# A change to a kernel

A Trainium2 kernel in Tile. Each change is traced through the code before it is run; then its result is given, and at the end why.

## The inputs

From the reference program:

~~~python
D_MODEL = 1024
BATCH = 1
SEQ = 512
DEPTH = 1
CONV_WIDTH = 512
CONV_K = 31
HGRN_HEADS = 4
HGRN_DK = 128
HGRN_DV = 128
HGRN_KW = HGRN_HEADS * HGRN_DK
HGRN_VW = HGRN_HEADS * HGRN_DV
CHUNK = 64
MEM_LEN = 256
XA_HEADS = 4
XA_HEAD_DIM = D_MODEL // XA_HEADS
N_GROUPS = 4
EXPERTS_PER_GROUP = 8
N_EXPERTS = N_GROUPS * EXPERTS_PER_GROUP
TOP_K = 2
D_FF = 512
EPS = 1e-6
ROUTER_BIAS_SCALE = 0.01
_COLS = (CONV_WIDTH, CONV_WIDTH, HGRN_KW, HGRN_KW, HGRN_VW, HGRN_VW, D_MODEL, D_MODEL)
IN_COLS = sum(_COLS)
SPLITS = [sum(_COLS[:i]) for i in range(1, len(_COLS))]
kernel_name = 'hybrid_conv_hgrn2_xattn_hmoe_layer'
_drawn_inputs = setup_inputs
def setup_inputs(seed: int = 0) -> dict:
    key = jax.random.key(seed)
    ks = iter(jax.random.split(key, 32))
    def nrm(shape, fan_in):
        return jax.random.normal(next(ks), shape, jnp.float32) * (fan_in ** -0.5)
    def gain(shape):
        return 1.0 + 0.02 * jax.random.normal(next(ks), shape, jnp.float32)
    def small(shape, scale):
        return scale * jax.random.normal(next(ks), shape, jnp.float32)
    L = DEPTH
    return {
        'x': jax.random.normal(next(ks), (BATCH, SEQ, D_MODEL), jnp.float32),
        'mem': jax.random.normal(next(ks), (BATCH, MEM_LEN, D_MODEL), jnp.float32),
        'norm_mix_g': gain((L, D_MODEL)),
        'w_in': nrm((L, D_MODEL, IN_COLS), D_MODEL),
        'conv_w': nrm((L, CONV_K, CONV_WIDTH), CONV_K),
        'conv_b': small((L, CONV_WIDTH), 0.02),
        'conv_ln_g': gain((L, CONV_WIDTH)),
        'conv_ln_b': small((L, CONV_WIDTH), 0.02),
        'conv_w_out': nrm((L, CONV_WIDTH, D_MODEL), CONV_WIDTH),
        'hgrn_lb_logits': small((L + 1, HGRN_KW), 0.5),
        'hgrn_onorm_g': gain((L, HGRN_DV)),
        'hgrn_w_out': nrm((L, HGRN_VW, D_MODEL), HGRN_VW),
        'w_mix_out': nrm((L, D_MODEL, D_MODEL), D_MODEL),
        'norm_xa_g': gain((L, D_MODEL)),
        'norm_mem_g': gain((L, D_MODEL)),
        'xa_w_q': nrm((L, D_MODEL, D_MODEL), D_MODEL),
        'xa_w_k': nrm((L, D_MODEL, D_MODEL), D_MODEL),
        'xa_w_v': nrm((L, D_MODEL, D_MODEL), D_MODEL),
        'xa_w_o': nrm((L, D_MODEL, D_MODEL), D_MODEL),
        'norm_ffn_g': gain((L, D_MODEL)),
        'router_group_w': nrm((L, D_MODEL, N_GROUPS), D_MODEL),
        'router_group_b': small((L, N_GROUPS), ROUTER_BIAS_SCALE),
        'router_expert_w': nrm((L, D_MODEL, N_EXPERTS), D_MODEL),
        'router_expert_b': small((L, N_EXPERTS), ROUTER_BIAS_SCALE),
        'moe_w_gate': nrm((L, N_EXPERTS, D_MODEL, D_FF), D_MODEL),
        'moe_w_up': nrm((L, N_EXPERTS, D_MODEL, D_FF), D_MODEL),
        'moe_w_down': nrm((L, N_EXPERTS, D_FF, D_MODEL), D_FF),
        'final_norm_g': gain((D_MODEL,)),
    }
def setup_inputs(seed=0):
    import zlib
    import numpy as np
    out = dict(_drawn_inputs(seed))
    spreads = {}
    factors = {'norm_mix_g': 3.029,
     'conv_b': 2.827,
     'conv_ln_g': 12.345,
     'conv_ln_b': 14.28,
     'hgrn_onorm_g': 5.244,
     'norm_xa_g': 8.0,
     'norm_mem_g': 4.897,
     'router_group_b': 44.264,
     'router_expert_b': 38.504,
     'final_norm_g': 9.73,
     'norm_ffn_g': 8.0}
    for name, (base, spread) in spreads.items():
        noise = np.random.default_rng([zlib.crc32(name.encode()), seed]).standard_normal(out[name].shape)
        drawn = base * np.exp(spread * noise) if base else spread * noise
        out[name] = jnp.asarray(drawn.astype(out[name].dtype))
    for name, factor in factors.items():
        out[name] = (out[name] * factor).astype(out[name].dtype)
    return out
~~~

## The kernel

This version passes the check below. Parts that the changes do not touch are left out, as marked.

~~~python
from contextlib import ExitStack
import numpy as np
import concourse.bacc as bacc
import concourse.bass as bass
import concourse.tile as tile
from concourse import bass_utils, mybir
from concourse._compat import with_exitstack
from concourse.bass import ds
F32 = mybir.dt.float32
F32R = mybir.dt.float32r
BF16 = mybir.dt.bfloat16
I32 = mybir.dt.int32
U8 = mybir.dt.uint8
AF = mybir.ActivationFunctionType
OP = mybir.AluOpType
AX = mybir.AxisListType
PSUM = bass.MemoryType.PSUM
SP, ACT, DVE = mybir.EngineType.SP, mybir.EngineType.Activation, mybir.EngineType.DVE
EPS = 1e-6
BIG = 1e30
T = 512
D = 1024
NB = 4
CW = 512
NH = 4
TAPS = 31
MEM = 256
NE = 32
FF = 512
LEVELS = (64, 32, 16, 8, 4, 2, 1)
NST = 4
HEAVY = 4
MIDS = 10
NTL = 16
SLACK = 3000
LA = 16
class Meter:
    def __init__(self, engine, cost):
        self.engine, self.cost, self.clock = engine, cost, 0.0
    def __getattr__(self, name):
        f = getattr(self.engine, name)
        def call(*args, **kw):
            out = args[0] if args else kw["out"]
            self.clock += self.cost(out, kw)
            return f(*args, **kw)
        return call
def free_size(ap):
    return int(np.prod(ap.shape[1:]))
def dve_cost(out, kw):
    return 160 + 1.05 * free_size(out)
def act_cost(out, kw):
    return 200 + 0.72 * free_size(out)
def no_cost(out, kw):
    return 0
def pe_cost(out, kw):
    n = free_size(out)
    if kw.get("lhsT") is not None and kw["lhsT"].dtype == F32R:
        return 0.42 * n if n >= 256 else 213
    return 1.68 * n if kw.get("lhsT") is not None else 110
@with_exitstack
def tile_layer(ctx, tc, x, mem, norm_mix_g, w_in, conv_w, conv_b, conv_ln_g, conv_ln_b, conv_w_out,
# ... lines 62 to 68 left out
    V, S, G, PE = meters
    def dump(name, ap):
        if dbg and name in dbg:
            nc.sync.dma_start(out=dbg[name], in_=ap)
# ... lines 73 to 77 left out
    const = ctx.enter_context(tc.tile_pool(name="const", bufs=1))
    keep = ctx.enter_context(tc.tile_pool(name="keep", bufs=1))
    pool = ctx.enter_context(tc.tile_pool(name="pool", bufs=3))
    psum = ctx.enter_context(tc.tile_pool(name="psum", bufs=8, space=PSUM))
    ctx.enter_context(tc.manual_schedule())
    def unit(name, dt=F32):
        return pool.tile([128, 2048], dt, name=name, tag="u", bufs=16)
    def side(name):
        return pool.tile([128, 1024], F32, name=name, tag="x", bufs=2)
    def q4(name, dt=F32, tag="o"):
        return pool.tile([128, 1024], dt, name=name, tag=tag, bufs=4 if tag == "o" else 3)
    def bank(name):
        return psum.tile([128, 512], F32, name=name, tag="b")
    plan = []
    def plan_t(w, c0, ncols, nk):
        for c in range(c0, c0 + ncols, 256):
            for k in range(0, nk, 4):
                plan.append((w, k, 4, c, 256))
    def plan_n(w, c0, ncols):
        for c in range(c0, c0 + ncols, 512):
            for k in range(0, 8, 2):
                plan.append((w, k, 2, c, 512))
    raws, splits, used = [], [], [0]
    RAW, SPL, WIDE = 4, 3, 16
    extra = []
    def push_raw():
# ... lines 104 to 116 left out
        raw = pool.tile([128, 1024], F32, name="raw", tag="raw", bufs=2)
# ... lines 118 to 120 left out
    def push_split(lo_eng=None):
        i = len(splits)
        while len(raws) <= i:
            push_raw()
        nk = plan[i][2]
        hi, lo = q4("wh", F32R, "wh"), q4("wl", F32R, "wl")
        raw = raws[i][:, i % 2 * 1024:][:, :1024] if i < WIDE else raws[i]
        S.copy(out=hi, in_=raw)
        (lo_eng or (V if i < WIDE and i % 2 else G)).tensor_tensor(out=lo, in0=raw, in1=hi.bitcast(F32), op=OP.subtract)
        splits.append(tuple(t.rearrange("p (k c) -> p k c", k=nk) for t in (hi, lo)))
    def ahead(i, spl=SPL):
        while len(splits) < min(i + spl, len(plan)):
            push_split()
        while len(raws) < min(i + (RAW if i >= WIDE else RAW + 2), len(plan)):
            push_raw()
        if extra:
            extra.pop(0)()
    def chunk(spl=SPL):
        i = used[0]
        used[0] += 1
        ahead(i, spl)
        return splits[i]
    threads = []
    done = set()
    def now():
        return max(m.clock for m in meters[:2])
    def pump():
        t0 = meters[3].clock
        for m in meters[:2]:
            m.clock = max(m.clock, t0)
        for t in list(threads):
            while meters[0].clock < meters[3].clock + SLACK and t[1] <= meters[3].clock:
                if not step(t):
                    break
    def step(t):
        try:
            t[1] = next(t[0]) or 0
        except StopIteration:
            threads.remove(t)
            return False
        return t[1] >= 0
    def drain(t=None):
        while threads if t is None else t in threads:
            step(t or threads[0])
    def start_thread(gen):
        t = [gen, 0]
        threads.append(t)
        return t
    def until(name):
        while name not in done:
            yield -1
    def mm3(ps, a, b, start, stop):
        if len(b[0].shape) == 3:
            ps = ps.rearrange("p (b t) -> p b t", t=128)
        PE.matmul(ps, lhsT=a[0], rhs=b[0], start=start, stop=False)
        PE.matmul(ps, lhsT=a[0], rhs=b[1], start=False, stop=False)
        PE.matmul(ps, lhsT=a[1], rhs=b[0], start=False, stop=stop)
    def gemm_t(ncols, nk, act, n, evac, parts=1, mid=None):
        for c in range(0, ncols, 256):
# ... lines 180 to 194 left out
            if parts > 1:
                m = n // parts
                for q in range(parts):
# ... lines 198 to 204 left out
                    if mid and q < parts - 1:
                        mid()
    def gemm_n(act, blocks, evac, stagger=False, mid=None, after={}):
        pss = [bank("pn") for _ in range(blocks)]
        def part(j, w, b):
            for kk in range(2):
                k = 2 * j + kk
                mm3(pss[b], [t[:, b * 128:(b + 1) * 128] for t in act(k)], [t[:, kk, :] for t in w],
                    k == 0, k == 7)
# ... lines 214 to 249 left out
    xs = keep.tile([128, NB, D], F32, name="xs")
# ... lines 251 to 255 left out
    for _ in range(2):
# ... lines 257 to 260 left out
        extra.append(lambda b=b: nc.sync.dma_start(out=xs[:, b, :], in_=x[b * 128:(b + 1) * 128, :]))
# ... lines 262 to 264 left out
    def carve(n, dt=F32):
        a = ca[:, cat[0]:cat[0] + n]
        cat[0] += n
        assert cat[0] <= 1024
        return a
# ... lines 270 to 274 left out
    ident = const.tile([128, 128], F32, name="ident")
    G.affine_select(ident, ones, pattern=[[1, 128]], compare_op=OP.is_equal, fill=0.0, base=0,
                    channel_multiplier=-1)
    identr = const.tile([128, 128], F32R, name="identr")
    V.tensor_copy(out=identr, in_=ident)
    onesr = const.tile([128, 128], F32R, name="onesr")
    V.tensor_copy(out=onesr, in_=ones)
    st = const.tile([128, 96], F32, name="st")
    def rsqrt_steps(v, y, t):
        V.tensor_scalar(y.bitcast(I32), v.bitcast(I32), 1, None, op0=OP.arith_shift_right)
        yield
        V.tensor_scalar(y.bitcast(I32), y.bitcast(I32), -1.0, float(0x5F3759DF), op0=OP.mult, op1=OP.add)
        yield
        for _ in range(3):
            V.scalar_tensor_tensor(t, y, -0.5, v, op0=OP.mult, op1=OP.mult)
            yield
            V.tensor_tensor(out=t, in0=t, in1=y, op=OP.mult)
            yield
            V.scalar_tensor_tensor(y, t, 1.5, y, op0=OP.add, op1=OP.mult)
            yield
    def rsqrt(ssq, y, t, n):
        V.tensor_scalar(ssq, ssq, 1.0 / n, EPS, op0=OP.mult, op1=OP.add)
        for _ in rsqrt_steps(ssq, y, t):
            pass
# ... lines 299 to 317 left out
    def act_pair(name, dt=F32R):
        hi = [unit(name + "h", dt) for _ in range(2)]
        lo = [unit(name + "l", dt) for _ in range(2)]
        hv, lv = ([t.rearrange("p (k t) -> p k t", k=4) for t in s] for s in (hi, lo))
        return hv, lv
    def taker(pair):
        return lambda k: (pair[0][k // 4][:, k % 4, :], pair[1][k // 4][:, k % 4, :])
    def transposed(src, k0, dst_h, dst_l):
        ps = bank("px")
        for k in range(4):
            PE.transpose(ps[:, k * 128:(k + 1) * 128], src[:, (k0 + k) * 128:(k0 + k + 1) * 128], ident)
        pv = ps.rearrange("p (k t) -> p k t", k=4)
        S.copy(out=dst_h, in_=pv)
        V.tensor_tensor(out=dst_l, in0=pv, in1=dst_h.bitcast(F32), op=OP.subtract)
    memT = [unit("memT", F32R).rearrange("p (k t) -> p k t", k=8) for _ in range(2)]
    gmem = tmp[:, 1152:1160]
    pg = bank("pg")
# ... lines 335 to 352 left out
    def act_m(k):
        return memT[0][:, k, :], memT[1][:, k, :]
    vec_at, at, small = {}, 0, []
# ... lines 356 to 365 left out
    def vec(name, i, n=1):
        return vecs[:, vec_at[name] + i:vec_at[name] + i + n]
# ... lines 368 to 373 left out
    trib = const.tile([128, 128], BF16, name="trib")
    onesb = const.tile([128, 128], BF16, name="onesb")
    it1 = const.tile([128, 128], F32, name="it1")
    dn = const.tile([128, 4], F32, name="dn")
    e_row = const.tile([128, 32], F32, name="e_row")
    e_col = const.tile([128, 1], I32, name="e_col")
    kc = const.tile([64, 8], F32, name="kc")
    R2 = const.tile([64, 64], F32, name="R2")
    base = const.tile([64, 32], F32, name="base")
    wr = const.tile([128, 8, 36], F32, name="wr")
    br = const.tile([128, 36], F32, name="br")
    gfn = const.tile([128, 8], F32, name="gfn")
    Mb = const.tile([128, 4, 32], BF16, name="Mb")
    ids = const.tile([1, 32], I32, name="ids")
    cnts = const.tile([1, 32], F32, name="cnts")
    PCo = const.tile([128, 4, 64], F32, name="PCo")
    tli = const.tile([1, 2 * NTL + 1], I32, name="tli")
# ... lines 391 to 466 left out
    def ev_key(i, ps):
        if i == 0:
            first_key.append(ps)
            return
        if i == 1:
            pr = bank("pr")
            PE.matmul(pr[:, :256], lhsT=ones, rhs=diag, start=True, stop=True)
            V.tensor_copy(out=rmem, in_=pr[:, :256])
            V.tensor_tensor(out=keyT[:, 0, :], in0=first_key[0], in1=rmem, op=OP.mult)
        V.tensor_tensor(out=keyT[:, i, :], in0=ps, in1=rmem, op=OP.mult)
    def ev_val(b, ps):
        S.activation(valN[:, b, c * 512:(c + 1) * 512], ps, AF.Copy, scale=st[:, 66 + b:67 + b])
# ... lines 479 to 482 left out
    def u4(name, dt=F32):
        return unit(name, dt).rearrange("p (c t) -> p c t", c=4)
# ... lines 485 to 488 left out
    def ev_f(i, ps):
        S.activation(cum[:, i, :], ps, AF.Tanh, scale=0.5)
        V.tensor_scalar(kT[:, i, :], cum[:, i, :], fa[:, 4 + i:5 + i], fa[:, i:i + 1], op0=OP.mult, op1=OP.add)
        V.tensor_scalar(cum[:, i, :], cum[:, i, :], fa[:, i:i + 1], fa[:, 8 + i:9 + i], op0=OP.mult, op1=OP.add)
    gemm_t(512, 8, act_h, T, ev_f)
    def ev_silu2(dst, name):
        def ev(i, ps):
            S.activation(dst[:, i, :], ps, AF.Tanh, scale=0.5)
            V.scalar_tensor_tensor(dst[:, i, :], dst[:, i, :], 1.0, ps, op0=OP.add, op1=OP.mult)
            if i == 3:
                done.add(name)
        return ev
    state = {}
    ohl = []
    def hgrn_state():
        ST, qe, ke, elast = (state[n] for n in ("ST", "qe", "ke", "elast"))
        hs = q4("hs")[:, :512].rearrange("p (h v) -> p h v", h=4)
        oN = u4("oN")
        ssq, y, t = st[:, 16:32], st[:, 32:48], st[:, 48:64]
        sq = q4("sq")
        for b in range(NB):
            po = bank("po")
# ... lines 511 to 516 left out
            if b < NB - 1:
                pk = bank("pk")
                for h in range(NH):
                    PE.transpose(pk[:, h * 128:(h + 1) * 128], ke[:, h, b * 128:(b + 1) * 128], ident)
                kn = q4("kn")[:, :512]
                S.copy(out=kn, in_=pk)
                yield now()
# ... lines 524 to 527 left out
                if b == 0:
                    V.tensor_copy(out=hs, in_=pst.rearrange("p (h v) -> p h v", h=4))
                else:
                    for h in range(NH):
                        V.scalar_tensor_tensor(hs[:, h, :], hs[:, h, :], elast[:, h * 4 + b:h * 4 + b + 1],
# ... lines 533 to 552 left out
            V.scalar_tensor_tensor(gT[:, h, :], ps, vec("on", 0), gT[:, h, :], op0=OP.mult, op1=OP.mult)
# ... lines 554 to 557 left out
    def hgrn_scores():
# ... lines 559 to 563 left out
        ST = u4("ST")
        state["ST"] = ST
        G.memset(ST, 0.0)
        def scores(li, left, right, at):
            for b in range(NB):
# ... lines 569 to 573 left out
                if li == 7:
                    V.copy_predicated(ST[:, b, :].rearrange("p (h t) -> p h t", h=4),
                                      masks[:, li:li + 1, :].to_broadcast([128, 4, 128]),
                                      ps.rearrange("p (h t) -> p h t", h=4))
                else:
                    m = LEVELS[li]
                    to, mask, sc = (t.rearrange("p (n two m) -> p n two m", two=2, m=m)[:, :, 1, :]
# ... lines 581 to 586 left out
        for li, m in enumerate(LEVELS):
# ... lines 588 to 594 left out
            if prev is None:
                yield from until("q")
            else:
                yield from scores(li - 1, prev, prev, at)
            V.tensor_tensor(out=zv[:, :, 0, :], in0=zv[:, :, 0, :], in1=kv[:, :, 0, :], op=OP.mult)
# ... lines 600 to 607 left out
        elast = const.tile([128, 16], F32, name="elast")
# ... lines 609 to 624 left out
    def col_sum(pair, name):
        ps = bank(name)
        for c in range(4):
            for j in range(2):
                PE.matmul(ps, lhsT=onesr, rhs=pair[j][:, c, :], start=c + j == 0, stop=c == 3 and j == 1)
        return ps
    def conv():
        cv = u4("cv")
        chl.extend((u4("ch", F32R), u4("cl", F32R)))
        def split_col(src, c):
            S.copy(out=chl[0][:, c, :], in_=src[:, c, :])
            V.tensor_tensor(out=chl[1][:, c, :], in0=src[:, c, :], in1=chl[0][:, c, :].bitcast(F32), op=OP.subtract)
# ... lines 637 to 652 left out
        pmu = col_sum(chl, "pmu")
        mu = q4("mu")[:, :512]
        S.activation(mu, pmu, AF.Copy, scale=1.0 / CW)
        sq = u4("sq")
# ... lines 657 to 664 left out
        pvar = col_sum(chl, "pvar")
        ln = q4("ln")
        y, t = ln[:, :512], ln[:, 512:]
        v = mu
# ... lines 669 to 674 left out
        for _ in range(3):
# ... lines 676 to 693 left out
        def ev_cg(i, ps):
            S.activation(uT[:, 2 * c + i, :], ps, AF.Tanh, scale=0.5)
        def ev_ca(i, ps):
            V.scalar_tensor_tensor(uT[:, 2 * c + i, :], uT[:, 2 * c + i, :], 1.0, ps, op0=OP.add, op1=OP.mult)
            done.add(("u", 2 * c + i))
# ... lines 699 to 706 left out
    def ev_gate(i, ps):
        w, i = i // 8, i % 8
        if i % 4 == 0:
            gates[w][i // 4] = u4("gate")
        S.activation(gates[w][i // 4][:, i % 4, :], ps, AF.Tanh, scale=0.5)
    gemm_t(2 * D, 8, act_h, T, ev_gate)
    drain(t_sc)
    def ev_rec(i, ps):
        t = gates[1][i // 4][:, i % 4, :]
        V.scalar_tensor_tensor(t, t, 1.0, ps, op0=OP.add, op1=OP.mult)
# ... lines 717 to 719 left out
    def ev_conv(i, ps):
        t0, t1 = (gates[w][i // 4][:, i % 4, :] for w in range(2))
        V.scalar_tensor_tensor(t0, t0, 1.0, ps, op0=OP.add, op1=OP.mult)
        V.tensor_tensor(out=t0, in0=t0, in1=t1, op=OP.add)
        h, l = (mT[j][i // 4][:, i % 4, :] for j in range(2))
        S.copy(out=h, in_=t0)
        G.tensor_tensor(out=l, in0=t0, in1=h.bitcast(F32), op=OP.subtract)
    gemm_t(D, 4, lambda k: (chl[0][:, k, :], chl[1][:, k, :]), T, ev_conv)
    gxa = q4("gxa")
    nc.sync.dma_start(out=gxa, in_=norm_xa_g.to_broadcast([128, D]))
    h2T = [[unit("h2", F32R).rearrange("p (b k t) -> p b k t", b=4, k=4) for _ in range(2)] for _ in range(2)]
    def resid(b, c, ps, half, col):
        t = xs[:, b, c * 512:(c + 1) * 512]
        V.scalar_tensor_tensor(t, ps, half, t, op0=OP.mult, op1=OP.add)
        sq = q4("sq")
        S.activation(sq[:, :512], t, AF.Square, accum_out=st[:, col + 4 * c + b:col + 4 * c + b + 1])
    xg = [unit("xg").rearrange("p (b d) -> p b d", b=NB) for _ in range(2)]
    def gained(b, c, eng):
        eng.tensor_tensor(out=xg[c][:, b, :], in0=xs[:, b, c * 512:(c + 1) * 512], in1=gxa[:, c * 512:(c + 1) * 512],
                          op=OP.mult)
    def h2_piece(b, c):
        transposed(xg[c][:, b, :], 0, h2T[0][c][:, b], h2T[1][c][:, b])
    def h2_first():
        for b in range(NB):
            gained(b, 0, G)
        yield now() + 5000
        for b in range(NB):
            h2_piece(b, 0)
            yield now()
    gemm_n(taker(mT), NB, lambda b, ps: resid(b, 0, ps, 0.5, 64))
    start_thread(h2_first())
    def ev_mix(b, ps):
        resid(b, 1, ps, 0.5, 64)
        gained(b, 1, V)
        if b:
            h2_piece(b - 1, 1)
    KV = {}
    def split_kv(h):
        t = unit("kv", F32R).rearrange("p (i two m) -> p i two m", i=4, two=2)
        for i, src in ((0, keyT[:, h * 2:h * 2 + 2, :]), (2, valN[:, :, h * 256:(h + 1) * 256])):
            S.copy(out=t[:, i], in_=src)
            V.tensor_tensor(out=t[:, i + 1], in0=src, in1=t[:, i].bitcast(F32), op=OP.subtract)
        KV[h] = t
# ... lines 763 to 767 left out
    def rest_of_h2():
        h2_piece(3, 1)
        V.tensor_tensor(out=st[:, 64:68], in0=st[:, 64:68], in1=st[:, 68:72], op=OP.add)
        rsqrt(st[:, 64:68], rq, st[:, 72:76], D)
        V.tensor_scalar(nrq, rq, -1.0 / 16.0, None, op0=OP.mult)
        V.tensor_scalar(rq, rq, 1.0 / 16.0, None, op0=OP.mult)
    mx, sm = st[:, 0:16], st[:, 16:32]
    oT = act_pair("oT")
    def act_q(k):
        return [h2T[i][k // 4][:, :, k % 4, :] for i in range(2)]
    PT = {}
    def scores(h, q2):
        Ps = q4("P").rearrange("p (b m) -> p b m", b=4)
        for b2 in range(2):
            ps = bank("psc")
# ... lines 783 to 799 left out
    def probs_t(h, Ps):
        PT[h] = unit("PT", F32R).rearrange("p (i c t) -> p i c t", i=2, c=2)
        for mc in range(2):
            ps = bank("ppt")
            for b in range(NB):
                PE.transpose(ps[:, b * 128:(b + 1) * 128], Ps[:, b, mc * 128:(mc + 1) * 128], ident)
            S.copy(out=PT[h][:, 0, mc, :], in_=ps)
            V.tensor_tensor(out=PT[h][:, 1, mc, :], in0=ps, in1=PT[h][:, 0, mc, :].bitcast(F32), op=OP.subtract)
    def pv_out(h):
        for k in range(2):
            i = h * 2 + k
            ps = bank("pot")
            for mc in range(2):
                mm3(ps, [KV[h][:, 2 + j, mc, k * 128:(k + 1) * 128] for j in range(2)],
                    [PT[h][:, j, mc, :] for j in range(2)], mc == 0, mc == 1)
            hi, lo = (oT[j][i // 4][:, i % 4, :] for j in range(2))
            S.copy(out=hi, in_=ps)
            V.tensor_tensor(out=lo, in0=ps, in1=hi.bitcast(F32), op=OP.subtract)
    Ps = {}
    for h in range(NH):
        q2 = [q4("q2", F32R).rearrange("p (k t) -> p k t", k=2) for _ in range(2)]
        def ev_q(i, ps):
            S.copy(out=q2[0][:, i, :], in_=ps)
            V.tensor_tensor(out=q2[1][:, i, :], in0=ps, in1=q2[0][:, i, :].bitcast(F32), op=OP.subtract)
        if h:
            gemm_t(256, 8, act_q, T, ev_q)
        else:
            gemm_t(256, 8, act_q, T, ev_q, parts=2, mid=rest_of_h2)
        if h > 0:
            probs_t(h - 1, Ps[h - 1])
        Ps[h] = scores(h, q2)
        if h < NH - 1:
            split_kv(h + 1)
        if h > 0:
            pv_out(h - 1)
    eviews = [w.rearrange("e (p k) c -> e p (k c)", k=k) for w, k in ((moe_w_gate, 8), (moe_w_up, 8), (moe_w_down, 4))]
    heavy = [[(NE - 1 - i, 32), (NST + i, 96)] for i in range(HEAVY)]
    mids = [*range(2, NST), *range(NST + HEAVY, NST + HEAVY + MIDS)]
    light = list(range(NST + HEAVY + MIDS, NE - HEAVY))
    triple = [[(mids[i], 64), (light[2 * i], 32), (light[2 * i + 1], 32)] for i in range(len(light) // 2)]
    rest = [(o, 64) for o in mids[len(triple):]]
    rest = [rest[i:i + 2] for i in range(0, len(rest), 2)]
    t, h, r = (iter(v) for v in (triple, heavy, rest[::-1]))
    blocks = [[(0, 64), (1, 64)]] + [next({"t": t, "h": h, "r": r}[c]) for c in "tthrhtrhtrhrt"]
    assert sorted(o for blk in blocks for o, cap in blk) == list(range(NE))
    nblk = len(blocks)
    def segments(p):
        res, s0 = [], 0
        for j, (o, cap) in enumerate(blocks[p]):
            off = 0
            while off < cap:
                n = 32 if s0 % 64 or cap - off < 64 else 64
                res.append((s0, n, j, off))
                s0, off = s0 + n, off + n
        return res
    def slots(p):
        return sum(cap for o, cap in blocks[p])
    eidx = [None] * NE
    loaded = {}
    def load_unit(src, i, name):
        u = unit(name)
        n = 2048 if nload[0] < 6 * NE - 1 else 1024
        for c in range(0, 2048, n):
            nc.sync.dma_start(out=u[:, c:c + n], in_=src[:, i * 2048 + c:i * 2048 + c + n])
        return u
    def load_halves(src, i, name):
        ts = []
        for h in range(2):
            tag = HALVES[nload[0]][h]
            ts.append(pool.tile([128, 1024], F32, name=name, tag=tag, bufs={"o": 4, "x": 2, "raw": 2}.get(tag, 3)))
            c = i * 2048 + h * 1024
            nc.sync.dma_start(out=ts[h], in_=src[:, c:c + 1024])
        return ts
    def rows_of(u, kk, n):
        if isinstance(u, list):
            u, kk, n = u[kk // (n // 2)], kk % (n // 2), n // 2
        return u.rearrange("p (k c) -> p k c", k=n)[:, kk, :]
    def expert_src(which, o):
        e = o if o < NST else eidx[o]
        v = eviews[which]
        return v[e] if isinstance(e, int) else v[ds(e, 1)].rearrange("e p c -> p (e c)")
    def loader():
        for p, blk in enumerate(blocks):
            for w in range(3):
                loaded[p, w] = [[] for _ in blk]
        for p, blk in enumerate(blocks):
            order = [(p, w, i, j) for w in range(3) for i in range(2) for j in range(len(blk))]
            if p == 0:
                late = order.pop()
            if p == 1:
                g0, g1, u0, u1, d0, d1 = order[0::3]
                order = [*EARLY[:2], d0, late, g0, d1, EARLY[2], g1, u0, u1, EARLY[3], *order[1::3], *order[2::3]]
            for q, w, i, j in order:
                if p > 1 and (q, w, i, j) in EARLY:
                    continue
                o = blocks[q][j][0]
                if o >= NST and eidx[o] is None:
                    eidx[o] = nc.values_load(ids[0:1, o:o + 1], engines=[SP], min_val=0, max_val=NE - 1)
                load = load_halves if nload[0] in HALVES else load_unit
                loaded[q, w][j].append(load(expert_src(w, o), i, "w" + "gud"[w]))
                yield
    EARLY = [(2, w, i, 0) for w in range(2) for i in range(2)]
    loads, nload, HALVES = loader(), [0], {
        14: ("wh", "wl"), 15: ("x", "raw"), 18: ("wh", "wl"), 19: ("wh", "wl"), 20: ("o", "o")}
    def load_ahead(n):
        while nload[0] < min(n, 6 * NE):
            next(loads)
            nload[0] += 1
    hb0 = unit("hb").rearrange("p (k t) -> p k t", k=4)
    G.memset(hb0[:, 0, 0:1], 0.0)
    for i in range(2, 12, 2):
        extra.append(lambda i=i: load_ahead(i))
    gemm_n(taker(oT), NB, lambda b, ps: resid(b, 0, ps, 1.0, 32),
           after={0: lambda: probs_t(3, Ps[3]), 1: lambda: pv_out(3)})
    plT, pl = bank("plT"), bank("pl")
    rtmp = q4("rtmp")
    rat = [0]
    def rt(*shape):
        n = int(np.prod(shape))
        a = rtmp[:, rat[0]:rat[0] + n]
        rat[0] += n
        assert rat[0] <= 1024
        if len(shape) == 2:
            a = a.rearrange("p (a b) -> p a b", a=shape[0])
        return a
    lg = rt(4, 36)
    hb1 = {}
    def x2_t(b, half):
        ps = bank("px")
        for k in range(4):
            PE.transpose(ps[:, k * 128:(k + 1) * 128], xs[:, b, (half * 4 + k) * 128:(half * 4 + k + 1) * 128], ident)
        return ps
    def half0():
        for b in range(NB):
            ps = x2_t(b, 0)
            V.tensor_copy(out=hb0[:, :, b * 128:(b + 1) * 128], in_=ps.rearrange("p (k t) -> p k t", k=4))
            yield now()
        for k in range(4):
            PE.matmul(plT[:36, :], lhsT=wr[:, k, :], rhs=hb0[:, k, :], start=k == 0, stop=False, skip_group_check=True)
    def turned(b):
        ps = x2_t(b, 1)
        hb1[b] = q4("hb1")
        S.copy(out=hb1[b][:, 0:512], in_=ps)
    def logits(b):
        sl = slice(b * 128, (b + 1) * 128)
        for k in range(4):
            PE.matmul(plT[:36, sl], lhsT=wr[:, 4 + k, :], rhs=hb1[b][:, k * 128:(k + 1) * 128], start=False,
                      stop=k == 3, skip_group_check=True)
        S.copy(out=hb1[b][:36, 512:640], in_=plT[:36, sl])
    def logits_back(b):
        PE.transpose(pl[:, b * 36:(b + 1) * 36], hb1[b][:36, 512:640], ident[:36, :36])
    def factor(b):
        v, y, t, p = (st[:, c + b:c + b + 1] for c in (32, 36, 40, 44))
        V.scalar_tensor_tensor(v, y, 1.0 / D, v, op0=OP.mult, op1=OP.add)
        yield
        yield from rsqrt_col(v, y, t, p)
# ... lines 956 to 959 left out
    PC = rt(4, 64)
    def route(b):
        def col(t):
            return t[:, b:b + 1]
# ... lines 964 to 988 left out
    def go_on(gens, n=99):
        for _ in range(n):
            for g in gens:
                next(g, None)
    def ev_o(b, ps):
        if b == 0:
            V.tensor_scalar(st[:, 32:36], st[:, 32:36], 1.0 / D, EPS, op0=OP.mult, op1=OP.add)
        if b == 3:
            go_on(ch[0:1], 1)
        if b:
            logits(b - 1)
        resid(b, 1, ps, 1.0, 32)
        if b == 1:
            go_on(ch[0:2], 10)
        if b == 2:
            go_on(ch[0:1], 4)
    def mid_o(b):
        if b == 0:
            drain()
        else:
            turned(b - 1)
        if b > 1:
            logits_back(b - 2)
            go_on(ch[0:1] if b == 2 else ch[1:3], 6)
    ppos = bank("ppos")
    def positions(b):
        for b2 in range(b + 1):
            PE.matmul(ppos[:, b * 32:(b + 1) * 32], lhsT=trib if b2 == b else onesb, rhs=Mb[:, b2, :],
                      start=b2 == 0, stop=b2 == b)
        yield
        V.tensor_tensor(out=PC[:, b, 0:32], in0=ppos[:, b * 32:(b + 1) * 32], in1=Mb[:, b], op=OP.mult)
        yield
    OHB = pool.tile([128, 1024], F32, name="OH", tag="raw", bufs=2).rearrange("p (i b s) -> p i b s", i=2, b=4)
    def one_hot(p, pc):
        OH = OHt[p] = OHB[:, p % 2]
        s0 = 0
        for o, n in blocks[p]:
            V.tensor_tensor(out=OH[:, :, s0:s0 + n], in0=it1[:, None, :n].to_broadcast([128, 4, n]),
                            in1=pc[:, :, o:o + 1].to_broadcast([128, 4, n]), op=OP.is_equal)
            s0 += n
        if s0 < 128:
            V.memset(OH[:, :, s0:], 0.0)
    def xt_rows(XT, ps, k):
        V.tensor_tensor(out=XT[:, k:k + 4, :], in0=ps.rearrange("p (k s) -> p k s", k=4),
                        in1=gfn[:, k:k + 4, None].to_broadcast([128, 4, 128]), op=OP.mult)
    def xt_tile():
        return side("XT").rearrange("p (k s) -> p k s", k=8)
    def gather(OH):
        XT = xt_tile()
        for k in range(8):
            if k % 4 == 0:
                ps = bank("pd")
            sl = slice(k % 4 * 128, k % 4 * 128 + 128)
            for b in range(NB):
                PE.matmul(ps[:, sl], lhsT=xs[:, b, k::8], rhs=OH[:, b, :],
                          start=b == 0, stop=b == NB - 1)
            if k % 4 == 3:
                xt_rows(XT, ps, k - 3)
        return XT
    OHt, XTt = {0: OHB[:, 0]}, {0: xt_tile()}
    g0 = [bank("pd") for _ in range(2)]
    def gather0(b):
        V.tensor_tensor(out=OHt[0][:, b].rearrange("p (j s) -> p j s", j=2),
                        in0=it1[:, None, :64].to_broadcast([128, 2, 64]),
                        in1=PC[:, b, 0:2, None].to_broadcast([128, 2, 64]), op=OP.is_equal)
        yield
        for k in range(8):
            PE.matmul(g0[k // 4][:, k % 4 * 128:k % 4 * 128 + 128], lhsT=xs[:, b, k::8],
                      rhs=OHt[0][:, b, :], start=b == 0 and k % 4 == 0, stop=b == NB - 1, skip_group_check=True)
            if b == NB - 1 and k % 4 == 3:
                xt_rows(XTt[0], g0[k // 4], k - 3)
            if k == 3:
                yield
    def chain(b):
        yield from factor(b)
        yield from route(b)
        yield from positions(b)
        yield from gather0(b)
# ... lines 1067 to 1091 left out
    if upto < 2:
        for b in range(NB):
            nc.sync.dma_start(out=out[b * 128:(b + 1) * 128, :], in_=xs[:, b, :])
        return
    for b in range(NB):
# ... lines 1097 to 1101 left out
    def order():
        rw = rt(2, 32)
        krow, krk = rw[:64, 0, :], rw[:64, 1, :]
        V.scalar_tensor_tensor(krow, ppos[:64, 128:160], 32.0, base, op0=OP.mult, op1=OP.add)
        V.scalar_tensor_tensor(kc[:, 1:2], pcnt[:64, :1], 32.0, kc[:, 2:3], op0=OP.mult, op1=OP.add)
        V.tensor_scalar(krk, krow, kc[:, 1:2], 0.0, op0=OP.is_gt, op1=OP.add, accum_out=kc[:, 4:5])
        for j in range(2):
            sl = slice(j * 32, (j + 1) * 32)
            V.tensor_scalar(R2[sl, sl], e_row[sl, :], kc[sl, 4:5], None, op0=OP.is_equal)
        V.tensor_copy(out=kc[:, 5:6], in_=pcnt[:64, :1])
# ... lines 1112 to 1125 left out
    def ordered_ids():
        pid = bank("pid")
        PE.matmul(pid[0:1, 0:32], lhsT=kc[0:32, 0:1], rhs=R2[0:32, 0:32], start=True, stop=True)
        PE.matmul(pid[0:1, 32:64], lhsT=kc[0:32, 5:6], rhs=R2[0:32, 0:32], start=True, stop=True)
        V.tensor_copy(out=ids, in_=pid[0:1, 0:32])
        V.tensor_copy(out=cnts, in_=pid[0:1, 32:64])
    def ordered():
        pct = bank("pct")
        for b in range(NB):
            PE.transpose(pct[:64, b * 128:(b + 1) * 128], PC[:, b, :], ident)
        pcs = q4("pcs")
        S.copy(out=pcs[:64, :512], in_=pct[:64, :])
        ppc = bank("ppc")
        for b in range(NB):
            PE.matmul(ppc[:, b * 64:(b + 1) * 64], lhsT=pcs[:64, b * 128:(b + 1) * 128], rhs=R2, start=True, stop=True)
        V.tensor_copy(out=PCo, in_=ppc[:, :256].rearrange("p (b e) -> p b e", b=4))
    def past_caps():
        t = q4("ext")[0:1, :]
        nx = t[:, 0:128].rearrange("p (a b) -> p a b", a=4)
        capr, crow, nex, endx = (t[:, 128 + 32 * i:160 + 32 * i] for i in range(4))
        V.memset(capr, 64.0)
        V.memset(capr[:, NST:NST + HEAVY], 96.0)
        V.memset(capr[:, NST + HEAVY + MIDS:], 32.0)
        V.tensor_tensor(out=crow, in0=cnts, in1=capr, op=OP.subtract)
        for i in range(4):
# ... lines 1151 to 1173 left out
    accs = [pool.tile([128, 1024], F32, name="acc", tag=tag, bufs=bufs)
            for tag, bufs in (("wh", 3), ("wl", 3), ("raw", 2), ("o", 4))]
    begun = []
    Y, OHT, WS, RS = {}, {}, {}, {}
    def acc(b):
        return accs[b]
    def turned_oh(OH):
        ps = bank("pst")
        for b in range(NB):
            PE.transpose(ps[:, b * 128:(b + 1) * 128], OH[:, b, :], ident)
        oht = q4("oht", F32R)[:, :512]
        S.copy(out=oht, in_=ps)
        return oht
    def token_cols(p, n):
        wc = pool.tile([128, 16], F32, name="wc", tag="wc", bufs=2).rearrange("p (b j) -> p b j", b=4)
        for j in range(n):
            o = blocks[p][j][0]
            V.tensor_copy(out=wc[:, :, j:j + 1], in_=PCo[:, :, 32 + o:33 + o])
        V.tensor_copy(out=wc[:, :, n:n + 1], in_=st[:, 36:40, None])
        return wc
    def slot_cols(p, n, wc=None):
        OH = OHt[p]
        if wc is None:
            wc = token_cols(p, n)
        pw = bank("pw")
        for s0 in range(0, slots(p), 64):
            for b in range(NB):
                PE.matmul(pw[s0:s0 + 64, 0:n + 1], lhsT=OH[:, b, s0:s0 + 64], rhs=wc[:, b, 0:n + 1],
                          start=b == 0, stop=b == NB - 1)
        wsl = pool.tile([128, 8], F32, name="wsl", tag="wsl", bufs=6)
        V.tensor_copy(out=wsl[:slots(p), 1:2], in_=pw[:slots(p), n:n + 1])
        RS[p] = wsl[:, 1:2]
        if n:
            for s0, m, j, off in segments(p):
                V.tensor_copy(out=wsl[s0:s0 + m, 0:1], in_=pw[s0:s0 + m, j:j + 1])
            WS[p] = wsl[:, 0:1]
    def proj(p, which, mid=None):
        ws = loaded[p, which]
        XT = XTt[p]
        ps = bank("pg")
        order = [(k, sg) for k in range(8) for sg in segments(p)]
        if p < 2:
            order.sort(key=lambda u: (u[0] // 4, p and -u[1][0], u[1]))
        for i, (k, (s0, n, j, off)) in enumerate(order):
            w = rows_of(ws[j][k // 4], k % 4, 4)
            PE.matmul(ps[s0:s0 + n, :], lhsT=XT[:, k, s0:s0 + n], rhs=w, start=k == 0, stop=k == 7)
            if mid and i == 5:
                mid()
        return ps
    def hidden(sg, hd, n=128):
        ph = bank("ph")
        for k in range(4):
            PE.transpose(ph[:, k * n:(k + 1) * n], sg[:n, k::4], ident[:n, :n])
        S.copy(out=hd[:, :4 * n], in_=ph[:, :4 * n])
    def weighted(pys, wsl, n=128):
        yh, yl = q4("yh", F32R, "wh"), q4("yl", F32R, "wl")
        for hf in range(2):
            sl = slice(hf * 512, (hf + 1) * 512)
            S.activation(yh[:n, sl], pys[hf][:n], AF.Copy, scale=wsl[:n])
            V.scalar_tensor_tensor(yl[:n, sl], pys[hf][:n], wsl[:n], yh[:n, sl].bitcast(F32),
                                   op0=OP.mult, op1=OP.subtract)
        return yh[:n], yl[:n]
    def down(p, hd):
        nw = slots(p)
        ws = loaded[p, 2]
        pys = [bank("py") for _ in range(2)]
        segs = segments(p)
        order = [(k, hf, sg) for k in range(4) for hf in range(2) for sg in segs]
        if p == nblk - 1:
            order = [u for sg in segs for u in order if u[0] < 2 and u[2] == sg] + \
                [u for u in order if u[0] > 1 and u[2] == segs[0]] + [u for u in order if u[0] > 1 and u[2] != segs[0]]
        for k, hf, (s0, n, j, off) in order:
            w = rows_of(ws[j][k // 2], k % 2, 2)[:, hf * 512:(hf + 1) * 512]
            PE.matmul(pys[hf][s0:s0 + n, :], lhsT=hd[:, k * nw + s0:k * nw + s0 + n], rhs=w, start=k == 0, stop=k == 3)
        return weighted(pys, WS[p], nw)
    def combine(oht, y, after=None):
        for b in range(NB):
            for hf in range(2):
                ps = bank("pc")
                sl = slice(hf * 512, (hf + 1) * 512)
                for i in range(2):
                    PE.matmul(ps, lhsT=oht[:y[i].shape[0], b * 128:(b + 1) * 128], rhs=y[i][:, sl], start=i == 0, stop=i == 1)
                V.tensor_tensor(out=acc(b)[:, sl], in0=ps, in1=acc(b)[:, sl] if begun else xs[:, b, sl], op=OP.add)
                if after:
                    after(b, hf)
        begun.append(1)
    def past(ntile):
        with tc.For_i(0, ntile, 1) as j:
            past_block(j)
    def past_block(j):
        oj = nc.values_load(tli[0:1, ds(j, 1)], engines=[SP, DVE], min_val=0, max_val=NE - 1)
        bj = nc.values_load(tli[0:1, ds(j + NTL, 1)], engines=[DVE], min_val=0, max_val=T)
        ej = nc.values_load(ids[0:1, ds(oj, 1)], engines=[SP], min_val=0, max_val=NE - 1)
        it6 = side("it6")
        G.iota(it6[:, :640], pattern=[[1, 640]], base=1, channel_multiplier=0, allow_small_or_imprecise_dtypes=True)
        pj = pool.tile([128, 16], F32, name="pj", tag="wc", bufs=2)
        pjw = pj[:, 4:12].rearrange("p (b j) -> p b j", j=2)
        V.tensor_copy(out=pj[:, 0:4, None], in_=PCo[:, :, ds(oj, 1)])
        V.tensor_copy(out=pjw[:, :, 0:1], in_=PCo[:, :, ds(oj + 32, 1)])
        V.tensor_copy(out=pjw[:, :, 1:2], in_=st[:, 36:40, None])
        OH = pool.tile([128, 1024], F32, name="OH", tag="raw", bufs=2)[:, :512].rearrange("p (b s) -> p b s", b=4)
        V.tensor_tensor(out=OH, in0=it6[:, ds(bj, 128)][:, None, :].to_broadcast([128, 4, 128]),
                        in1=pj[:, 0:4, None].to_broadcast([128, 4, 128]), op=OP.is_equal)
        XT = gather(OH)
        oht = turned_oh(OH)
        pw = bank("pw")
        for b in range(NB):
            PE.matmul(pw[:, :2], lhsT=OH[:, b, :], rhs=pjw[:, b, :], start=b == 0, stop=b == NB - 1)
        wsl = pool.tile([128, 8], F32, name="wsl", tag="wsl", bufs=6)
        V.tensor_copy(out=wsl[:, 0:2], in_=pw[:, :2])
        ws = [[load_unit(v[ds(ej, 1)].rearrange("e p c -> p (e c)"), i, "w") for i in range(2)] for v in eviews]
        def proj1(which):
            ps = bank("pg")
            for k in range(8):
                w = ws[which][k // 4].rearrange("p (k c) -> p k c", k=4)[:, k % 4, :]
                PE.matmul(ps, lhsT=XT[:, k, :], rhs=w, start=k == 0, stop=k == 7)
            return ps
        t = q4("sghd")
        sg, hd = t[:, :512], t[:, 512:]
        S.activation(sg, proj1(0), AF.Silu, scale=wsl[:, 1:2])
        V.scalar_tensor_tensor(sg, proj1(1), wsl[:, 1:2], sg, op0=OP.mult, op1=OP.mult)
        hidden(sg, hd)
        pys = []
        for hf in range(2):
            ps = bank("py")
            for k in range(4):
                w = ws[2][k // 2].rearrange("p (k c) -> p k c", k=2)[:, k % 2, hf * 512:(hf + 1) * 512]
                PE.matmul(ps, lhsT=hd[:, k * 128:(k + 1) * 128], rhs=w, start=k == 0, stop=k == 3)
            pys.append(ps)
        combine(oht, weighted(pys, wsl[:, 0:1]))
    def gain_rows(row):
        gfin = unit("gfin")[:, :D]
        for hf in range(2):
            ps = bank("pgf")
            PE.matmul(ps, lhsT=ident[0:1, 0:1].to_broadcast([1, 128]), rhs=row[:, hf * 512:(hf + 1) * 512],
                      start=True, stop=True)
            S.copy(out=gfin[:, hf * 512:(hf + 1) * 512], in_=ps)
        return gfin
    def known():
        ordered_ids()
        slot_cols(0, 0)
        combine_weights()
        load_ahead(28)
    order()
    for p in range(nblk):
        if p == nblk - 1:
            grow = q4("grow", tag="wl")[0:1, :]
            nc.scalar.dma_start(out=grow, in_=final_norm_g[None, :])
            ntile = nc.values_load(tli[0:1, 2 * NTL:2 * NTL + 1], min_val=0, max_val=NTL)
        if p:
            load_ahead(6 * sum(len(blk) for blk in blocks[:p + 1]) + 16)
        if p and p + 1 < nblk:
            one_hot(p + 1, PCo)
            wc = token_cols(p + 1, len(blocks[p + 1]))
        t = q4("sghd")
        sg, hd = t[:, :512], t[:, 512:]
        n = slots(p)
        pg = proj(p, 0, None if p else known)
        S.activation(sg[:n], pg[:n], AF.Silu, scale=RS[p][:n])
        if p and p + 1 < nblk:
            slot_cols(p + 1, len(blocks[p + 1]), wc)
        if p > 1:
            combine(OHT[p - 1], Y[p - 1])
        if p == nblk - 1:
            OHT[p] = turned_oh(OHt[p])
            gfin = gain_rows(grow)
        pu = proj(p, 1)
        V.scalar_tensor_tensor(sg[:n], pu[:n], RS[p][:n], sg[:n], op0=OP.mult, op1=OP.mult)
        if p == 1:
            combine(OHT[0], Y[0])
        if p:
            if 1 < p < nblk - 1:
                XTt[p + 1] = gather(OHt[p + 1])
            hidden(sg, hd, n)
            if p < nblk - 1:
                OHT[p] = turned_oh(OHt[p])
            Y[p] = down(p, hd)
            if p == 1:
                XTt[2] = gather(OHt[2])
            if p == 3:
                past_caps()
        else:
            ordered()
            hidden(sg, hd, n)
            one_hot(p + 1, PCo)
            OHT[p] = turned_oh(OHt[p])
            slot_cols(p, len(blocks[p]))
            wc = token_cols(p + 1, len(blocks[p + 1]))
            Y[p] = down(p, hd)
            slot_cols(p + 1, len(blocks[p + 1]), wc)
            XTt[p + 1] = gather(OHt[p + 1])
    past(ntile)
    res = [unit("res").rearrange("p (b d) -> p b d", b=2) for _ in range(2)]
    def norm2(b):
        v, t1, y, t = (st[:, c + b:c + b + 2] for c in (0, 4, 8, 12))
        V.scalar_tensor_tensor(v, t1, 1.0, v, op0=OP.mult, op1=OP.add)
        yield
        V.tensor_scalar(v, v, 1.0 / D, EPS, op0=OP.mult, op1=OP.add)
        yield
        yield from rsqrt_steps(v, y, t)
    fin = [norm2(0), norm2(2)]
    def store(b):
        rb, a = res[b // 2][:, b % 2, :], st[:, 8 + b:9 + b]
        if b == 3:
            V.scalar_tensor_tensor(rb, acc(b), a, gfin, op0=OP.mult, op1=OP.mult)
        elif b == 1:
            V.tensor_scalar(rb, rb, a, None, op0=OP.mult)
        else:
            S.activation(rb, rb, AF.Copy, scale=a)
        nc.sync.dma_start(out=out[b * 128:(b + 1) * 128, :], in_=rb)
    def last(b, hf):
        sl = slice(hf * 512, (hf + 1) * 512)
        t = q4("sq", tag="wl")
        S.activation(t[:, :512], acc(b)[:, sl], AF.Square, accum_out=st[:, 4 * hf + b:4 * hf + b + 1])
        if b < 3:
            G.tensor_tensor(out=res[b // 2][:, b % 2, sl], in0=acc(b)[:, sl], in1=gfin[:, sl], op=OP.mult)
        if b * 2 + hf >= 5:
            go_on(fin[0:1], 2 if b == 2 else 1)
    combine(OHT[nblk - 1], Y[nblk - 1], last)
    go_on(fin[0:1], 5)
    go_on(fin, 12)
# ... lines 1395 to 1399 left out
INPUTS = ("x", "mem", "norm_mix_g", "w_in", "conv_w", "conv_b", "conv_ln_g", "conv_ln_b", "conv_w_out",
# ... lines 1401 to 1403 left out
def kernel(**inputs):
    nc = bacc.Bacc("TRN2", target_bir_lowering=False, num_devices=1)
    arrays, aps = {}, []
    for name in INPUTS:
        a = np.ascontiguousarray(inputs[name])
        arrays[f"in_{name}_dram"] = a
        aps.append(nc.dram_tensor(f"in_{name}_dram", a.shape, mybir.dt.from_np(a.dtype), kind="ExternalInput").ap())
    o = nc.dram_tensor("out_0_dram", (1, T, D), F32, kind="ExternalOutput").ap()
    with tile.TileContext(nc) as tc:
        tile_layer(tc, *aps, o)
    r = bass_utils.run_bass_kernel_spmd(nc, [arrays], core_ids=[0])
    return r.results[0]["out_0_dram"]
~~~

## The check

Each version is built for the chip and then run in the instruction-level simulator with its race detector on. The run must end, and the outputs must be finite and agree with the reference within bounds. A version can fail by a data race, a semaphore race, a deadlock, NaN or inf, wrong values, a read of memory that it has not written, or a refusal by the build. The simulator fills memory that was never written with NaN and refuses most reads of bytes that still belong to an earlier tile. Tile gives a tile its slot at its first write; tiles of one tag take their slots in the order in which the code first writes them, while other ready work may be reordered; a deadlock over slots is found when the kernel is built.

## Change 1, to the kernel above

~~~diff
--- before.py
+++ after.py
@@ -840,7 +840,7 @@
     rest = [(o, 64) for o in mids[len(triple):]]
     rest = [rest[i:i + 2] for i in range(0, len(rest), 2)]
     t, h, r = (iter(v) for v in (triple, heavy, rest[::-1]))
-    blocks = [[(0, 64), (1, 64)]] + [next({"t": t, "h": h, "r": r}[c]) for c in "tthrhtrhtrhrt"]
+    blocks = [[(0, 64), (1, 64)]] + [next({"t": t, "h": h, "r": r}[c]) for c in "tthrthrhtrhrt"]
     assert sorted(o for blk in blocks for o, cap in blk) == list(range(NE))
     nblk = len(blocks)
     def segments(p):
@@ -1264,14 +1264,14 @@
         oj = nc.values_load(tli[0:1, ds(j, 1)], engines=[SP, DVE], min_val=0, max_val=NE - 1)
         bj = nc.values_load(tli[0:1, ds(j + NTL, 1)], engines=[DVE], min_val=0, max_val=T)
         ej = nc.values_load(ids[0:1, ds(oj, 1)], engines=[SP], min_val=0, max_val=NE - 1)
-        it6 = side("it6")
+        it6 = unit("it6")
         G.iota(it6[:, :640], pattern=[[1, 640]], base=1, channel_multiplier=0, allow_small_or_imprecise_dtypes=True)
         pj = pool.tile([128, 16], F32, name="pj", tag="wc", bufs=2)
         pjw = pj[:, 4:12].rearrange("p (b j) -> p b j", j=2)
         V.tensor_copy(out=pj[:, 0:4, None], in_=PCo[:, :, ds(oj, 1)])
         V.tensor_copy(out=pjw[:, :, 0:1], in_=PCo[:, :, ds(oj + 32, 1)])
         V.tensor_copy(out=pjw[:, :, 1:2], in_=st[:, 36:40, None])
-        OH = pool.tile([128, 1024], F32, name="OH", tag="raw", bufs=2)[:, :512].rearrange("p (b s) -> p b s", b=4)
+        OH = OHB[:, nblk % 2]
         V.tensor_tensor(out=OH, in0=it6[:, ds(bj, 128)][:, None, :].to_broadcast([128, 4, 128]),
                         in1=pj[:, 0:4, None].to_broadcast([128, 4, 128]), op=OP.is_equal)
         XT = gather(OH)
@@ -1281,25 +1281,23 @@
             PE.matmul(pw[:, :2], lhsT=OH[:, b, :], rhs=pjw[:, b, :], start=b == 0, stop=b == NB - 1)
         wsl = pool.tile([128, 8], F32, name="wsl", tag="wsl", bufs=6)
         V.tensor_copy(out=wsl[:, 0:2], in_=pw[:, :2])
-        ws = [[load_unit(v[ds(ej, 1)].rearrange("e p c -> p (e c)"), i, "w") for i in range(2)] for v in eviews]
+        def weights(which):
+            return [load_unit(eviews[which][ds(ej, 1)].rearrange("e p c -> p (e c)"), i, "w") for i in range(2)]
         def proj1(which):
-            ps = bank("pg")
+            ps, ws = bank("pg"), weights(which)
             for k in range(8):
-                w = ws[which][k // 4].rearrange("p (k c) -> p k c", k=4)[:, k % 4, :]
-                PE.matmul(ps, lhsT=XT[:, k, :], rhs=w, start=k == 0, stop=k == 7)
+                PE.matmul(ps, lhsT=XT[:, k, :], rhs=rows_of(ws[k // 4], k % 4, 4), start=k == 0, stop=k == 7)
             return ps
         t = q4("sghd")
         sg, hd = t[:, :512], t[:, 512:]
         S.activation(sg, proj1(0), AF.Silu, scale=wsl[:, 1:2])
         V.scalar_tensor_tensor(sg, proj1(1), wsl[:, 1:2], sg, op0=OP.mult, op1=OP.mult)
         hidden(sg, hd)
-        pys = []
-        for hf in range(2):
-            ps = bank("py")
-            for k in range(4):
-                w = ws[2][k // 2].rearrange("p (k c) -> p k c", k=2)[:, k % 2, hf * 512:(hf + 1) * 512]
-                PE.matmul(ps, lhsT=hd[:, k * 128:(k + 1) * 128], rhs=w, start=k == 0, stop=k == 3)
-            pys.append(ps)
+        pys, ws = [bank("py") for _ in range(2)], weights(2)
+        for k in range(4):
+            for hf in range(2):
+                PE.matmul(pys[hf], lhsT=hd[:, k * 128:(k + 1) * 128],
+                          rhs=rows_of(ws[k // 2], k % 2, 2)[:, hf * 512:(hf + 1) * 512], start=k == 0, stop=k == 3)
         combine(oht, weighted(pys, wsl[:, 0:1]))
     def gain_rows(row):
         gfin = unit("gfin")[:, :D]
@@ -1335,6 +1333,7 @@
         if p > 1:
             combine(OHT[p - 1], Y[p - 1])
         if p == nblk - 1:
+            past(ntile)
             OHT[p] = turned_oh(OHt[p])
             gfin = gain_rows(grow)
         pu = proj(p, 1)
@@ -1362,7 +1361,6 @@
             Y[p] = down(p, hd)
             slot_cols(p + 1, len(blocks[p + 1]), wc)
             XTt[p + 1] = gather(OHt[p + 1])
-    past(ntile)
     res = [unit("res").rearrange("p (b d) -> p b d", b=2) for _ in range(2)]
     def norm2(b):
         v, t1, y, t = (st[:, c + b:c + b + 2] for c in (0, 4, 8, 12))
~~~

### Trace

1. The hunks in diff order:
 - The block string goes from "tthrhtrhtrhrt" to "tthrthrhtrhrt", so the kinds of blocks 5 and 6 swap.
 - `it6` moves from tag "x" to tag "u".
 - `OH` in `past_block` becomes `OHB[:, nblk % 2]` instead of a new "raw" tile.
 - Weight loads in `past_block` are split by projection (two "u" tiles at a time), and reads go through `rows_of`.
 - The down product interleaves two "py" banks, k outermost.
 - `past(ntile)` moves from after the block loop into block nblk-1, after `combine(OHT[p - 1], Y[p - 1])` and before `turned_oh(OHt[p])`, `gain_rows` and `proj(p, 1)`.

2. Block string. The old string has t=5, h=4, r=4; the new one has t=5, h=4, r=4. `mids` is 2, 3 and 8..17 (12 entries), `light` is 18..27, `triple` has 5 and `rest` has 7 singles in 4 groups. Every iterator is used up exactly, the sorted assertion holds, and nblk = 14. Block 5 is now 64+32+32 and block 6 is 32+96, both 128 slots. `segments` for 32+96 gives (0,32), (32,32), (64,64), the same as for other heavy blocks. `EARLY` and `HALVES` touch only block 2 and loads 14 to 20, before block 5.

3. Does the swap upset the load order on "u"? `load_ahead(6 * sum(...) + 16)` runs 16 units past the end of block p. The furthest load needs the slot of block p's last unit, which `down(p, hd)` reads without needing a later DMA. That holds whatever the sizes of blocks p and p+1. Closed.

4. Slots of "u" at the moved loop. Block 13 is a triple: 6 gate, 6 up and 6 down units, 18 in all. Loads 17 and 18 wait for gate units, which `proj(13, 0)` releases before the loop. At the loop the 6 up and 6 down units are live, 12 of 16, leaving 4. `gfin` is now first written after the loop, and `res` later still.
 Body, by order of first writes: `it6` takes 1, gate units 2 (3 in use), up unit 0 the fourth. Up unit 1 needs a release: `it6` was last read by the one-hot `V.tensor_tensor`, before any projection. The down units wait for gate units, read by `proj1(0)`. At no point do more than two weights plus possibly `it6` have to be live at once. The six-at-once list that would have needed 6 slots is gone. No cycle.

5. Slots of "x" (2). `XTt[13]` was gathered in block 12 and is read again by `proj(13, 1)` after the loop, so it holds one. `XTt[12]` was last read by `proj(12, 1)`. The body's `XT` takes the other, and `it6` no longer asks for a third.

6. Slots of "raw" (2). `OHB` is live until `turned_oh(OHt[13])` and accs[2] holds the second. No new "raw" tile is requested. Does the reused half still hold something wanted? nblk % 2 = 0; `OHt[13] = OHB[:, 1]`. Half 0 was `OHt[12]`, read by `gather`, `slot_cols` and `turned_oh` in blocks 11 and 12, all in code before the write. `OHB[:, 0]` is [128, 4, 128], the shape of the one-hot and of `OH[:, b, :]` in the matmuls. The write covers all of it. Tile orders the write after those reads. Half 1 is untouched.

7. Slots of "o" (4). Live at the loop: accs[3] and block 13's `sghd`, whose `sg` is read after the loop. `OHT[12]` was consumed by the combine just before. The body adds `oht` and its own `sghd`: exactly 4. `OHT[13]` comes only after, when the body's tiles are free. In the old place the four were accs[3], `OHT[13]`, `oht` and `sghd`, so a hidden long-lived "o" tile would not have fitted there either. `PC` in `rtmp` is last read in `ordered`, block 0.

8. Tags "wh" and "wl" (3 each). `grow` is in "wl" and is now live across the loop until `gain_rows`. With accs[1] and the body's `yl` that makes 3; `Y[12]` is already consumed. "wh" holds accs[0] and `yh`. "wsl" (6) holds block 13's tile plus one; "wc" (2) has one in the body. All fit.

9. PSUM, 8 banks. `pg` of block 13 was read by the Silu before the loop and `pu` is allocated after it, so no bank is live across. The two `pys` accumulate in separate banks, each with start at k=0 and stop at k=3. The Trainium skill's PSUM page says a starting matmul clears the bits of its own bank only, so interleaving groups in two banks is harmless.

10. New reads. `rows_of(ws[k // 4], k % 4, 4)` gets a tile, not a list, and gives [128, 512]: the old view. `rows_of(ws[k // 2], k % 2, 2)` gives [128, 1024], then the half is cut as before. In `load_unit`, nload is 192, so n = 1024 and two DMAs cover 2048 columns. `eviews[which][ds(ej, 1)]` is the same source as `v[ds(ej, 1)]`. `it6[:, ds(bj, 128)]` ends at most at 640, exactly what `G.iota` wrote.

11. Is everything the loop reads ready? `ntile` is loaded at the top of block 13, `tli` comes from `past_caps` at p == 3, and `PCo` and `ids` from block 0. `begun` is already non-empty, so the body adds to accs and not to `xs`. accs are last written by `combine(12)`; Tile keeps the read-modify-write order. The final `combine(OHT[13], Y[13], last)` still comes after both, so the sum of squares sees the full sum. Only the swap of blocks 5 and 6 changes the order of additions.

12. Could block 13's up and down loads, possibly in flight at loop entry and read after the loop, lose their completion count at a back edge? These are ordinary tile reads, and Tile generates those waits and its loop synchronisation itself. The kernel has no hand-written semaphore here. No printed line breaks it, though this is a new kind of crossing. `XTt[13]`, `sg` and `RS[13]` cross too, as compute-written tiles.

13. Nothing in the loop overwrites `st[:, 36:40]`, `WS[13]` or `RS[13]`, and `past_block` binds its own `t`, `sg`, `hd`. No SBUF tag grows in size. Lines inside `past_caps` and `combine_weights` are left out, but the moved code uses them no differently.

14. Weighing: no fault was found. The riskiest access is the in-loop write of `OHB[:, 0]` beside the live `OHt[13]`, closed by `OHB[:, p % 2]` with p = 13. The tightest count is "u" with 4 free slots, closed by the per-projection `weights(which)`. The remaining doubt is the weight DMAs crossing the loop. The version is expected to pass.

Verdict before the run: it passes the check (chance of passing: 86 in 100).

### Result

The version deadlocked.

~~~text
DeadlockException: Deadlock detected!
Tile it6_7587 (needed by I-7544, BassTileLoopBlock from kernel.py::1261) is waiting for a slot of tag 'u' of pool 'pool' (bufs=16); only 12 of that tag's slots are held (by wd_7291, wd_7293, wd_7295, wd_7297, wd_7480, wd_7482, wu_7279, wu_7281, wu_7283, wu_7285, wu_7287, wu_7289), but this control-flow block can't start until as many are free as its body uses.
If the tiles on a line above must be live at the same time, raise bufs= for their tag or give some of them another tag.
  line 1410, in kernel: with tile.TileContext(nc) as tc:
~~~

## Trying a fix

The message refuses entry to the loop block: tag "u" has 16 slots and 12 are held, six by `wu` and six by `wd` tiles of block 13, leaving 4. The body writes seven "u" tiles: `it6` and two weights for each of three projections. Reuse between projections does not make 4 suffice, because the block waits until all the slots its body uses are free. Step 4 counted only tiles live together. The moved `past(ntile)` stands before `proj(p, 1)`, whose reads would release the six `wu` tiles, so waiting cannot help. At least seven slots must be free at entry. Entering after `pu` is evacuated leaves six `wd` and 10 free. `turned_oh` must follow the loop too: its "o" tile, `accs[3]`, block 13's `sghd` and the body's two would need five of four.

~~~diff
--- before.py
+++ after.py
@@ -1333,10 +1333,10 @@
         if p > 1:
             combine(OHT[p - 1], Y[p - 1])
+        pu = proj(p, 1)
+        V.scalar_tensor_tensor(sg[:n], pu[:n], RS[p][:n], sg[:n], op0=OP.mult, op1=OP.mult)
         if p == nblk - 1:
             past(ntile)
             OHT[p] = turned_oh(OHt[p])
             gfin = gain_rows(grow)
-        pu = proj(p, 1)
-        V.scalar_tensor_tensor(sg[:n], pu[:n], RS[p][:n], sg[:n], op0=OP.mult, op1=OP.mult)
         if p == 1:
             combine(OHT[0], Y[0])
~~~

Seven body tiles fit the 10 free "u" slots even without reuse. Tag "o" needs four of four, "wl" three of three with `grow`, and "x" gains a slot because `XTt[13]` has been read. `pu` is evacuated before the loop, so all eight PSUM banks can be free. The remaining risk is a further entry demand hidden by this one, or the six DMA-written `wd` tiles crossing the loop. Both weigh less than the mended count. Chance of passing: 83 in 100.

The patched version passed the check.

The run confirms that entry after `pu` is evacuated builds and passes the check; the patched version was not run on a chip. It cures the fault, giving up `proj(13, 1)` behind the loop, while the six `wd` tiles still cross it. "At least seven slots must be free at entry" is not shown: the runs show only that 4 is too few and 10 suffice. Cutting the body's "u" tiles to four would be another place to mend.

## Why change 1 failed

The rule comes from the message: a control-flow block is charged at its start for the slots that its body uses, not one first write at a time. The body's own charge is not printed; seven, one per distinct tile, is likely. It cannot be a plain total for every tag, since the body calls `bank` more than 8 times. Before the change the loop ran after all blocks, with block 13's weights read, and `it6` was in tag "x".

On a chip. The build stops while the instructions are being ordered, so no program exists and nothing reaches a chip.

The trace in hindsight. Step 4 went wrong. It counted correctly "12 of 16, leaving 4", then let releases inside the body feed later tiles of the same body: "Up unit 1 needs a release: `it6` was last read by the one-hot". It assumed without checking that a loop takes its slots as straight-line code does.

Its remark "The six-at-once list that would have needed 6 slots is gone" is true of the list only: `weights` still calls `load_unit` six times per trip. Setting those tiles and `it6` beside the free slots, with every holder read only after the loop, would have exposed the risk. Step 14 repeats the error when it calls the count "closed by the per-projection `weights(which)`".

Step 12 placed the remaining doubt on weight DMAs that cross the loop. The patched version still carries the down weights across it and passes. Steps 5, 7 and 8 did not lean on releases inside the body: their counts for "x", "o", "wh" and "wl" fit with all of the body's tiles of each tag counted at loop entry.

To carry over. When a Tile loop moves to a point where tiles stay live across it, compare each tag's free slots at loop entry with the distinct tiles that the body creates, and count no release inside the body or behind the loop towards them. This is a cautious bound: a tag such as "b", of which the body creates more tiles than there are slots, can still build.
